# A change to a kernel

A Trainium2 kernel in raw Bass. Each change is traced through the code before it is run; then its result is given, and at the end why.

## The inputs

From the reference program:

~~~python
D_MODEL = 2048
BATCH = 1
SEQ = 256
DEPTH = 1
HEAD_DIM = 128
N_HEADS_SB = (D_MODEL // HEAD_DIM) // 2
N_HEADS_DSA = (D_MODEL // HEAD_DIM) - N_HEADS_SB
SB_WIDTH = N_HEADS_SB * HEAD_DIM
DSA_WIDTH = N_HEADS_DSA * HEAD_DIM
IDX_HEADS = 16
IDX_DIM = 64
TOPK_MAX = 256
ROPE_THETA = 500000.0
ROPE_FRACTION = 4
D_FF = 5504
CONV_WIDTH = 3
Q_BLOCK = 128
EPS = 1e-6
NEG_BIG = -1e30
COL_SIZES = (
    SB_WIDTH, SB_WIDTH, SB_WIDTH,
    DSA_WIDTH, HEAD_DIM, HEAD_DIM,
    IDX_HEADS * IDX_DIM, IDX_DIM,
    IDX_HEADS,
)
IN_COLS = sum(COL_SIZES)
SPLIT_POINTS = tuple(int(v) for v in np.cumsum(COL_SIZES)[:-1])
_first_inputs = first_inputs
_narrow_inputs = first_inputs
DEPTH_2 = 2
CHUNK = 64
A_HEADS = 6
A_DIM = A_HEADS * HEAD_DIM
B_HEADS = 6
B_Q_LORA = 512
B_KV_LORA = 256
B_NOPE = 128
B_ROPE = 64
B_V = 128
B_DIM = B_HEADS * B_V
ROPE_THETA_2 = 10000.0
C_HEADS = 4
C_QK = 64
C_V = 2 * C_QK
C_DIM = C_HEADS * C_V
REL_BUCKETS = 32
REL_MAX_DIST = 128
def setup_inputs(seed=0):
    out = dict(first_inputs(seed))
    for name, value in second_inputs(seed + 1).items():
        if name != "x":
            out[name + "_2"] = value
    return out
def setup_inputs(seed=0):
    import zlib
    import numpy as np
    out = dict(_drawn_inputs(seed))
    spreads = {}
    factors = {'norm_g_2': 8.0,
     'b_forget_2': 4.833,
     'mla_q_norm_g_2': 8.0,
     'w_uq_2': 4.701,
     'mla_kv_norm_g_2': 8.0,
     'w_ukv_2': 3.452,
     'lambda_q1_2': 8.0,
     'lambda_k1_2': 8.0,
     'lambda_q2_2': 64.0,
     'lambda_k2_2': 64.0,
     'diff_subln_g_2': 8.0,
     'rel_bias_2': 2.907,
     'final_norm_g_2': 8.795}
    for name, (base, spread) in spreads.items():
        noise = np.random.default_rng([zlib.crc32(name.encode()), seed]).standard_normal(out[name].shape)
        drawn = base * np.exp(spread * noise) if base else spread * noise
        out[name] = __import__('jax').numpy.asarray(drawn.astype(out[name].dtype))
    for name, factor in factors.items():
        out[name] = (out[name] * factor).astype(out[name].dtype)
    return out
~~~

## The kernel

This version passes the check below. Parts that the changes do not touch are left out, as marked.

~~~python
from contextlib import ExitStack
import numpy as np
import concourse.bass as bass
from concourse import mybir
F32 = mybir.dt.float32
F32R = mybir.dt.float32r
I32 = mybir.dt.int32
ALU = mybir.AluOpType
ACT = mybir.ActivationFunctionType
AX = mybir.AxisListType
P = 128
T = 256
# ... lines 13 to 68 left out
def build_program(nc, x, c, positions, w_ada, b_ada, norm1_g, w_in, sb_norm_g, dsa_norm_g, w_out, norm2_g,
# ... lines 70 to 76 left out
    with ctx:
# ... lines 78 to 98 left out
        PS = ctx.enter_context(nc.psum_tensor("PS", [P, 8, 512], F32))
        sems = {}
        def S(name):
            if name not in sems:
                sems[name] = ctx.enter_context(nc.semaphore(name))
            return sems[name]
# ... lines 105 to 250 left out
        def three_terms(pe, parts, hi_at, lo_at, first, last):
            def term(part, k, start=False, stop=False):
                bank, o, lh, ll, wh, wl, *stationary = part
# ... lines 254 to 258 left out
            for part in parts:
                term(part, 0, start=first and part[0] not in seen)
                seen.add(part[0])
                term(part, 1)
            pe.wait_ge(S("lo_done"), lo_at)
            left = [part[0] for part in parts]
            for part in parts:
                left.remove(part[0])
                mm = term(part, 2, stop=last and part[0] not in left)
# ... lines 268 to 316 left out
        def ada_reduce(pe, u, bank=7):
# ... lines 318 to 346 left out
        def ada_out(dve, u, bank=7):
# ... lines 348 to 357 left out
        def ada_kts(part, s8):
            if part == 3:
                return range(12 + s8, 13 + s8) if s8 < 4 else range(0)
            return range(4 * part + s8 // 2, 4 * part + s8 // 2 + s8 % 2)
# ... lines 362 to 364 left out
        def chunk_sp(sp, ph, it, par, n=None, ada=None):
# ... lines 366 to 407 left out
        def first_hooks(who, prep, lead=3):
# ... lines 409 to 419 left out
        def head_sp(sp, i):
            c, s = HEAD[i]
            slot_sp(sp, first_pieces[c], prod["w_in"].g0 + i, s)
        def head_hi(act, q):
            hi(act, prod["w_in"].g0 + q // 2, 0, 4, q % 2, 2 * 496)
        def head_lo(dve, q):
            lo(dve, prod["w_in"].g0 + q // 2, 0, q % 2, 2 * 496)
# ... lines 427 to 503 left out
        def piece_pe(pe, pc, after, stat=None):
# ... lines 505 to 939 left out
        def prep_w_in(who, tally):
            def go(eng, kp):
                if who == "pe":
                    if kp < 7:
                        ge(eng, S("h_dve"), kp)
# ... lines 945 to 954 left out
        def prep_x(who, l, scale, tally):
            x0 = 8 + 8 * l
            def go(eng, kp):
                if who == "pe":
                    eng.wait_ge(S("x_add"), x0 + 2 * (kp // 2 + 1))
                    if kp in (2, 3):
                        eng.wait_ge(S("h_dve"), tally.at("ts") - 1)
# ... lines 962 to 975 left out
        def late_x(who, prep, add=None):
# ... lines 977 to 982 left out
        def turn_split(eng, who, kp, tally, src, scale, bias, bank=None, ft=None, dst=None):
# ... lines 984 to 986 left out
            if who == "pe":
                if bank is None:
                    ge(eng, S("h_dve"), t0 - 3)
# ... lines 990 to 996 left out
            if who == "dve":
# ... lines 998 to 1004 left out
                op.then_inc(S("h_dve"), 1)
            elif who == "act":
                eng.wait_ge(S("h_dve"), t0 + 1)
# ... lines 1008 to 1011 left out
        def input_norm(who, l, tally, chain=None):
# ... lines 1013 to 1037 left out
            def bias_pe(eng):
                eng.wait_ge(S("rel_in"), 32)
                eng.wait_ge(S("h_dve"), tally.at("ts"))
# ... lines 1041 to 1059 left out
        def turn(eng, who, jobs, tally, bank=None):
# ... lines 1061 to 1222 left out
        def rope(eng, chain, view, start, heads, pitch, off, half, cos, sin, tmp):
            def part(o):
# ... lines 1225 to 1228 left out
            x1, x2 = part(0), part(half)
# ... lines 1230 to 1342 left out
        def run_up(eng, who, prep, stat=None, tally=None):
# ... lines 1344 to 1397 left out
            for i in range(2):
                for part in range(4):
                    pair(i * 4 + (part + 1), (0, 1), ada=(i + 10, part))
# ... lines 1401 to 1560 left out
        def ix_dve(dve, gi, part, chain):
# ... lines 1562 to 1566 left out
            for i in heads[part * half:(part + 1) * half]:
# ... lines 1568 to 1576 left out
            if part:
# ... lines 1578 to 1648 left out
        def block1_beside(eng, who, tally, chain=None):
# ... lines 1650 to 1662 left out
            for gi in range(len(IXG)):
# ... lines 1664 to 1668 left out
                else:
                    for part in range(2):
                        at(t + 4 + part, lambda e, gi=gi, part=part: ix_dve(e, gi, part, chain))
# ... lines 1672 to 1805 left out
        def part(col, per, t, hf, r=slice(0, P)):
# ... lines 1807 to 1811 left out
        def fox_jobs(l):
# ... lines 1813 to 1823 left out
            return [dict(qk=lambda hf, i=i: [(part(AQ, 6, i, hf), upto(AQ, 6, 6 + i, hf))],
# ... lines 1825 to 1837 left out
        def diff_jobs(l):
            jobs = []
            for i in range(4):
                for s in range(2):
                    r = slice(64 * s, 64 * s + 64)
                    job = dict(qk=lambda hf, i=i, r=r: [(part(CQ, 4, i, hf, r), upto(CQ, 4, 4 + i, hf, r))],
# ... lines 1844 to 1893 left out
        def block2_beside(eng, who, l, tally, chain=None):
# ... lines 1895 to 1905 left out
            for part, t in (("act", 21), ("dve", 22), ("act_scale", 23), ("pe", 24)):
                if part.startswith(who):
                    at(t, lambda part=part: latent_norm(eng, part, l, tally, chain))
# ... lines 1909 to 1946 left out
        def scale_row(eng, who, l, tally):
            if who == "pe":
                eng.wait_ge(S("osc_diag"), l + 1)
                eng.wait_ge(S("h_dve"), tally.at("ts"))
# ... lines 1951 to 1954 left out
                eng.wait_ge(S("osc_row"), l + 1)
        def rope_q(dve, l, chain):
            evicted(dve, pieces[l][6])
            rp = CST[:, C_ROPE:C_ROPE + P].rearrange("p (h i) -> p h i", h=2)
            rope(dve, chain, QR, 0, 6, 64, 0, 32, rp[:, :, 0:32], rp[:, :, 32:64], WK[:, 0:1536])\
                .then_inc(S("rope_q"), 1)
        def block2_tail(eng, who, l, tally, chain=None):
            def go(e, kt):
                if who == "dve" and kt == 2:
                    diff_scale(e, l, chain)
                for k in range(2):
                    if kt == (4 if who == "pe" else 7) + k:
                        if who == "pe" and k == 0:
                            e.wait_ge(S("dn_out"), l + 1)
                        turn(e, who, [merged2_turns(l)[k]], tally, 7)
            return go
        def att2_turns_b():
            return [(lambda j, h: QR[:, h, j * P:(j + 1) * P], tiles(QR, 0, P, 2), 2, None),
                    (lambda j, h: QR[:, h, T:T + P], tiles(QR, T, P, 1), 1, None),
                    (lambda j, h: KXv[:, h, :], tiles(KXv, 0, P, 1), 1, None)]
        def merged2_turns(l):
            return [(lambda j, h, k=k: b2(h, CQ + (2 * k + j) * P),
                     MT[:, 12 + 2 * k:14 + 2 * k, :].rearrange("p j (h x) -> p j h x", h=2), 2,
                     [SUBC[:, l:l + 1]] * 2) for k in range(2)]
        def merged2(kt):
            return AD[:, 1024 + kt * T:1024 + (kt + 1) * T] if isinstance(kt, int) else \
                AD[:, bass.ds(kt * T + 1024, T)]
        def ffn_src(kt):
            return BIG[:, kt * T:(kt + 1) * T] if isinstance(kt, int) else BIG[:, bass.ds(kt * T, T)]
        def merged1_src(kt):
            return merged1(kt)
        def latent_split(eng, who, l, kp, tally):
            col = lambda kt: BCQ + kt * P
            sc = lambda kt: (PV[:, V_MQ + 4 * l + kt:V_MQ + 4 * l + kt + 1] if kt < 4 else
                             PV[:, V_MK + 2 * l + kt - 4:V_MK + 2 * l + kt - 3])
            turn_split(eng, who, kp, tally, lambda j, h: b2(h, col(2 * kp + j)), sc, None,
                       dst=tuple(t[:, kp * 512:(kp + 1) * 512] for t in (LATHI, LATLO)))
        def latent_norm(eng, part, l, tally, chain=None):
            at = [0, 512, 1024, 1280]
            parts = [(b2(h, c, n), WK[:, at[i]:at[i] + n])
                     for i, (c, n, h) in enumerate(((BCQ, 512, 0), (BCQ, 512, 1), (BCKV, 256, 0), (BCKV, 256, 1)))]
            if part == "act":
                evicted(eng, pieces[l][1])
            if part in ("act", "dve", "pe"):
                k = rms(eng, part, parts, [512, 512, 256, 256], tally, chain)
            if part == "act_scale":
                eng.wait_ge(S("rm_r"), tally.at("rm"))
                for h in range(2):
                    op = eng.activation(b2(h, BCQ, 512), b2(h, BCQ, 512), ACT.Copy, scale=ST[:, 24 + h:25 + h])
                op.then_inc(S("ln_act"), 1)
            elif part == "dve":
                for h in range(2):
                    op = eng.tensor_scalar(b2(h, BCKV, 256), b2(h, BCKV, 256), ST[:, 26 + h:27 + h], None, ALU.mult)
                op.then_inc(S("ln_dve"), 1)
            elif part == "pe":
                eng.wait_ge(S("ln_act"), l + 1)
                eng.wait_ge(S("ln_dve"), l + 1)
        def diff_stats(eng, who, l, tally, chain=None):
            parts = [(b2(h, CQ + i * P), WK[:, (4 * h + i) * P:(4 * h + i + 1) * P]) for h in range(2) for i in range(4)]
            rms(eng, who, parts, [P] * 8, tally, chain)
        def diff_scale(dve, l, chain):
            for h in range(2):
                v = b2(h, CQ, 512).rearrange("p (a x) -> p a x", a=4)
                op = dve.tensor_tensor(v, v, ST[:, 24 + 4 * h:28 + 4 * h].unsqueeze(2).broadcast_to((P, 4, P)),
                                       ALU.mult)
            chain(op)
            evicted(dve, pieces[l][-1])
            for h in range(2):
                op = dve.tensor_tensor(b2(h, CQ, 512), b2(h, CQ, 512), b2(h, CG, 512), ALU.mult)
            op.then_inc(S("dn_out"), 1)
        WEV1 = prod["w_in"].c0 + 11
        NSET, NLATE = 11, 12
        block = ctx.enter_context(nc.Block())
        @block.sync
        def _(sp):
            ty = Tally()
            sp.dma_start(TR0[:, 0:16], c.rearrange("a (p k) -> p (a k)", p=P)).then_inc(S("c_in"), 16)
            for u in range(4):
                for kt in range(KT):
                    ada_load(sp, u, kt)
# ... lines 2035 to 2042 stand in the diff
            head_sp(sp, 10)
            head_sp(sp, 11)
            for m in range(4):
                ada_load(sp, *mac_of(m))
            block1_input(sp, "sp", None)
            gate_row_out(sp, "sp", 0)
            def gate1_in(sp, i):
                if i == 7:
                    sp.wait_ge(S("ds_full"), 4)
                    for half in range(2):
                        gate_row_in(sp, 0, half, GROW1[half])
            kout(sp, "sp", "w_out", w_out[0], 16, None, ty, macs=MAC_OUT, order=W_OUT_ORDER, early=gate1_in)
            run_up(sp, "sp", None)
            for i in range(4):
                down_load(sp, i)
            sp.wait_ge(S("ada_red"), 12)
            gate_row_out(sp, "sp", 1)
            for half in range(2):
                gate_row_in(sp, 1, half, GROW2[half])
            sp.wait_ge(S("rel_w"), 16)
            sp.dma_start(AD[:, 1024:1024 + D], final_norm_g.rearrange("(a n) -> a n", a=1).broadcast_to((P, D)))\
              .then_inc(S("fin_in"), 16)
            ra = rel_dram.ap()
            toeplitz = bass.AP(tensor=ra.tensor, offset=0, ap=[[1, P], [REL, 4], [1, T]])
            sp.dma_start(AD[:, 3072:4096].rearrange("p (a k) -> p a k", a=4), toeplitz).then_inc(S("rel_in"), 16)
            sp.dma_start(AD[:, 4096:4096 + P], table[:, C_FLIP:C_FLIP + P]).then_inc(S("rel_in"), 16)
            kout(sp, "sp", "w_down", w_down[0], FT, None, ty, ahead=range(4))
            for l in range(2):
                block2_input(sp, "sp", l)
                kout(sp, "sp", f"w_out_2{l}", w_out_2[l], 16, None, ty)
            sp.wait_ge(S("st_hi"), 16 + 2 * FT + 32 + 17)
            sp.dma_start(WK[:, 0:D], final_norm_g_2.rearrange("(a n) -> a n", a=1).broadcast_to((P, D)))\
              .then_inc(S("fin_in"), 16)
            for h, o, by_act, by_dve in ((0, 0, 1, 0), (0, 1024, 2, 1), (1, 1024, 2, 3), (1, 0, 3, 3)):
                sp.wait_ge(S("y_act"), by_act)
                ge(sp, S("y_dve"), by_dve)
                sp.dma_start(out[0, h * P:(h + 1) * P, o:o + 1024], Xv[:, h, o:o + 1024]).then_inc(S("y_out"), 16)
            sp.wait_ge(S("y_out"), 64)
        @block.scalar
        def _(act):
            ty = Tally()
            chain = Chain(act, S("act_chain"))
            act.wait_ge(S("c_in"), 16)
            act.activation(TR0[:, 32:48], TR0[:, 0:16], ACT.Exp, scale=-1.0).then_inc(S("c_exp"), 1)
            rows = BIG[:, 2 * D:2 * D + 6 * P].rearrange("p (t x) -> p t x", t=6)
            act.dma_start(CST[:, :], table[:, 0:C_W]).then_inc(S("set_in"), 16)
            o = 0
            for vec, n in ((norm1_g[0], 16), (sb_norm_g[0], 8), (dsa_norm_g[0], 8), (norm2_g[0], 16),
                           (norm_g_2.rearrange("l n -> (l n)"), 32), (mla_q_norm_g_2.rearrange("l n -> (l n)"), 8),
                           (mla_kv_norm_g_2.rearrange("l n -> (l n)"), 4),
                           (diff_subln_g_2.rearrange("l n -> (l n)"), 2), (final_norm_g, 16)):
                act.dma_start(rows[o:o + n, 0, :], vec.rearrange("(r x) -> r x", x=P)).then_inc(S("set_in"), 16)
                o += n
            act.dma_start(rows[0:96, 5, :], b_ada[0].rearrange("(r x) -> r x", x=P)).then_inc(S("set_in"), 16)
            act.wait_ge(S("x_in"), 32)
            prep_norm(act, "act", ty, chain)
            with nc.allow_non_contiguous_dma(reason="256 positions"):
                act.dma_start(TR0[:, 16:18].bitcast(I32), positions.rearrange("a (h p) -> p (a h)", p=P))\
                  .then_inc(S("set_late"), 16)
            act.dma_start(rows[0:2 * FT, 1, :], conv_b[0].rearrange("(r x) -> r x", x=P)).then_inc(S("set_late"), 16)
            for i in range(3):
                act.dma_start(rows[0:2 * FT, 2 + i, :], conv_w[0, i].rearrange("(r x) -> r x", x=P))\
                  .then_inc(S("set_late"), 16)
            for i, v in enumerate((lambda_q1_2, lambda_k1_2, lambda_q2_2, lambda_k2_2)):
                act.dma_start(WK[0:1, 1536 + i * P:1536 + (i + 1) * P], v.rearrange("l n -> (l n)").rearrange("(a n) -> a n", a=1))\
                  .then_inc(S("set_late"), 16)
            act.dma_start(TR0[0:32, 20:24], rel_bias_2).then_inc(S("set_late"), 16)
            act.dma_start(WK[0:32, 2304:2304 + REL], onehot).then_inc(S("set_late"), 16)
            act.dma_start(BFG, b_forget_2.rearrange("l n -> (l n)").rearrange("(a n) -> a n", a=1)
# ... lines 2112 to 2118 stand in the diff
                        act.activation(TRIG[:, 1], TR0[:, 48:96].rearrange("p (h i) -> p h i", h=2), ACT.Sin)
                        act.activation(TRIG[:, 0], TR0[:, 96:144].rearrange("p (h i) -> p h i", h=2), ACT.Sin)\
# ... lines 2121 to 2129 stand in the diff
            block1_input(act, "act", block1_beside(act, "act", ty))
            stick_breaking_start(act, "act", ty)
            kout(act, "act", "w_out", w_out[0], 16, merged1_src, ty, order=W_OUT_ORDER, ahead=(0, 1, 8, 9),
                 early=stick_breaking_rest(act, "act", ty), wait=stick_breaking_rows("act"),
                 beside=lambda e, kt: rms_x_squares(e, 0, 0, b1_junk) if kt == 8 else None)
            up_hi(act, 0)
            up_hi(act, 1)
            prep_norm(act, "act", ty, chain, x0=0, before_scale=lambda e: (up_hi(e, 2), up_hi(e, 3)))
            act.wait_ge(S("scol"), 5)
            run_up(act, "act", prep_turn("act", None, None, ty))
            prep = prep_x("act", 0, None, ty)
            kout(act, "act", "w_down", w_down[0], FT, ffn_src, ty, ahead=(0, 1),
                 wait=lambda e, kt: e.wait_ge(S("ff_out"), kt // 2 + 1), beside=early_x("act", 0, prep, None))
            for l in range(2):
                block2_input(act, "act", l, first=late_x("act", prep), second=input_norm("act", l, ty, chain),
                             beside=block2_beside(act, "act", l, ty))
                turned(act, ty)
                out2_start(act, "act", l, ty)
                prep = prep_x("act", 1, None, ty)
                kout(act, "act", f"w_out_2{l}", w_out_2[l], 16, merged2, ty, beside=early_x("act", 1, prep, None) if l == 0
                     else lambda e, kt: (rms_x_squares(e, 24, 0, xn_junk), ty.add("rm_sq", 4)) if kt == 8 else None,
                     early=block2_tail(act, "act", l, ty), ahead=(0, 1, 2), split_ahead=(0, 1),
                     wait=lambda e, kt, l=l: turned(e, ty) if kt == 12 else
                     e.wait_ge(S("gated2"), 2 * l + 1 + kt // 6) if kt in (0, 6) else None)
            final_tail(act, "act", ty)
        @block.vector
        def _(dve):
            ty = Tally()
            chain = Chain(dve, S("dve_chain"))
            dve.wait_ge(S("c_exp"), 1)
            e = TR0[:, 32:48]
            chain(dve.tensor_scalar(e, e, 1.0, None, ALU.add))
            chain(dve.reciprocal(e, e))
            dve.tensor_tensor(CS, TR0[:, 0:16], e, ALU.mult).then_inc(S("c_silu"), 1)
            dve.wait_ge(S("c_silu"), 1)
            dve.wait_ge(S("x_in"), 32)
            prep_norm(dve, "dve", ty, chain)
            dve.wait_ge(S("set_in"), 16 * NSET)
            dve.wait_ge(S("par_mm"), 1)
            dve.tensor_copy(PV[:, 0:V_CB], PS[:, 6, 0:V_CB])
            dve.tensor_copy(BADA[:, :], PS[:, 4, 384:480]).then_inc(S("par_out"), 1)
            dve.wait_ge(S("par_out"), 1)
            def later_parameters():
                dve.wait_ge(S("set_late"), 16 * NLATE)
                dve.wait_ge(S("par_mm"), 2)
                dve.tensor_copy(PV[:, V_CB:V_W], PS[:, 5, 0:V_W - V_CB])
                dve.tensor_scalar(WK[0:4, 1024:1024 + REL], PS[0:4, 4, 0:REL], 8.0, None, ALU.mult)\
                   .then_inc(S("rel_t"), 1)
                dve.tensor_tensor(PV[:, V_NG:V_NG + 16], PV[:, V_NG:V_NG + 16], PV[:, V_FN:V_FN + 16], ALU.mult)
                for l in range(2):
                    op = dve.tensor_scalar(SUBC[:, l:l + 1], PV[:, V_SL + l:V_SL + l + 1], 1.0 - LAM0[l], None, ALU.mult)
                chain(op)
            def angles():
                ang = TR0[:, 48:96].rearrange("p (h i) -> p h i", h=2)
                rnd = TR0[:, 96:144].rearrange("p (h i) -> p h i", h=2)
                pos = TR0[:, 18:20]
                chain(dve.tensor_copy(pos, TR0[:, 16:18].bitcast(I32)))
                for h in range(2):
                    op = dve.tensor_scalar(ang[:, h], CST[:, C_INV:C_INV + 24], pos[:, h:h + 1], None, ALU.mult)
                chain(op)
                chain(dve.tensor_scalar(rnd, ang, float(1 / (2 * np.pi)), 12582912.0, ALU.mult, ALU.add))
                chain(dve.tensor_scalar(rnd, rnd, 12582912.0, None, ALU.subtract))
                two_pi, parts = 2 * np.pi, []
                for bits in (5, 16, 40):
                    part = float(np.float32(np.floor(two_pi * 2.0 ** bits) / 2.0 ** bits)) if bits < 40 else float(two_pi)
                    parts.append(part)
                    two_pi -= part
                for part in parts:
                    chain(dve.scalar_tensor_tensor(ang, rnd, -part, ang, ALU.mult, ALU.add))
                chain(dve.tensor_scalar(ang, ang, 3.1415925, -3.1415925, ALU.min, ALU.max))
                chain(dve.scalar_tensor_tensor(rnd, ang, -1.0, ang, ALU.mult, ALU.max))
                dve.tensor_scalar(rnd, rnd, -1.0, float(np.pi / 2), ALU.mult, ALU.add).then_inc(S("ang"), 1)
                for l in range(2):
                    for z in range(2):
                        q, k = (WK[0:1, 1536 + (2 * z + s) * P + 64 * l:1600 + (2 * z + s) * P + 64 * l] for s in range(2))
                        o = q
                        op = dve.tensor_tensor_reduce(o, q, k, 1.0, 0.0, ALU.mult, ALU.add,
                                                      TR0[0:1, 144 + 2 * z + l:145 + 2 * z + l])
                op.then_inc(S("lam_dot"), 1)
            def lambdas():
                dve.wait_ge(S("lam_exp"), 1)
                chain(dve.tensor_tensor(TR0[0:1, 28:30], TR0[0:1, 26:28], TR0[0:1, 24:26], ALU.subtract))
                for l in range(2):
                    op = dve.tensor_scalar(TR0[0:1, 28 + l:29 + l], TR0[0:1, 28 + l:29 + l], LAM0[l], None, ALU.subtract)
                op.then_inc(S("lam_row"), 1)
            prep = prep_w_in("dve", ty)
            for s in range(4):
                for q in range(max(6 * s - 2, 0), 6 * s):
                    head_lo(dve, q)
# ... lines 2219 to 2227 stand in the diff
                ada_out(dve, s)
                dve.wait_ge(S("ada_out"), s + 1)
                dve.scalar_tensor_tensor(SCOL[:, 4 * s:4 * s + 4], MODC[:, 16 + 4 * s:20 + 4 * s], 1.0,
                                         PV[:, V_N1 + 4 * s:V_N1 + 4 * s + 4], ALU.add, ALU.mult).then_inc(S("scol"), 1)
# ... lines 2232 to 2238 stand in the diff
            for q in (22, 23):
                head_lo(dve, q)
                head_mac(dve, q)
            dve.wait_ge(S("rel_w"), 16)
            block1_input(dve, "dve", block1_beside(dve, "dve", ty, chain))
            stick_breaking_start(dve, "dve", ty)
            def add_out(e, kt):
                if kt == 1:
                    kout_add(e, "dve", "w_out", 16, 0, ty, True, GROW1, 32)
                if kt == 6:
                    ada_out(e, 8, 1)
            kout(dve, "dve", "w_out", w_out[0], 16, merged1_src, ty, macs=MAC_OUT, beside=add_out, order=W_OUT_ORDER,
                 ahead=(0, 8, 9), early=stick_breaking_rest(dve, "dve", ty, chain), wait=stick_breaking_rows("dve"))
            kout_add(dve, "dve", "w_out", 16, 1, ty, True, GROW1, 32, own_last=True, between=lambda e: up_lo(e, 0))
            ada_out(dve, 9, 2)
            dve.wait_ge(S("ada_out"), 10)
            dve.scalar_tensor_tensor(SCOL, MODC[:, 64:80], 1.0, PV[:, V_N2:V_N2 + 16], ALU.add, ALU.mult)\
               .then_inc(S("scol"), 1)
            dve.wait_ge(S("scol"), 5)
            dve.wait_ge(S("x_add"), 8)
            prep_norm(dve, "dve", ty, chain, x0=0)
            run_up(dve, "dve", prep_turn("dve", lambda kt: SCOL[:, kt:kt + 1], lambda kt: MODC[:, 48 + kt:49 + kt], ty),
                   stat=ty.at("ts"))
            ffn_dve_gate(dve, 21, 1)
            prep = prep_x("dve", 0, lambda kt: PV[:, V_NG + kt:V_NG + kt + 1], ty)
            kout(dve, "dve", "w_down", w_down[0], FT, ffn_src, ty, ahead=(0,),
                 beside=early_x("dve", 0, prep, lambda e: kout_add(e, "dve", "w_down", FT, 0, ty, True, GROW2)))
            add = lambda e: kout_add(e, "dve", "w_down", FT, 1, ty, True, GROW2)
            def gains(i):
                if i == 0:
                    dve.wait_ge(S("fin_in"), 32)
                final_gain(dve, i % 2, i // 2, ty.add("rm_sq"), ty)
            for l in range(2):
                block2_input(dve, "dve", l, first=late_x("dve", prep, add), second=input_norm("dve", l, ty, chain),
                             beside=block2_beside(dve, "dve", l, ty, chain))
                out2_start(dve, "dve", l, ty, chain)
                prep = prep_x("dve", 1, lambda kt: PV[:, V_NG + 16 + kt:V_NG + 17 + kt], ty)
                first = lambda e, l=l: kout_add(e, "dve", f"w_out_2{l}", 16, 0, ty, False)
                add = lambda e, l=l: kout_add(e, "dve", f"w_out_2{l}", 16, 1, ty, False)
                kout(dve, "dve", f"w_out_2{l}", w_out_2[l], 16, merged2, ty, beside=early_x("dve", 1, prep, first) if l == 0
                     else lambda e, kt, first=first: first(e) if kt == 1 else gains(kt - 10) if 10 <= kt < 14 else None,
                     early=block2_tail(dve, "dve", l, ty, chain), ahead=(0, 1), split_ahead=(0, 1))
            final_tail(dve, "dve", ty, chain)
        @block.gpsimd
        def _(pool):
            ty = Tally()
            chain = Chain(pool, S("pool_chain"))
            pool.memset(KX[:, :], 0.0).then_inc(S("kx_zero"), 1)
            prep = prep_turn("pool", None, None, ty)
            for kp in range(8):
                prep(pool, kp)
            for z in range(2):
                kout_add(pool, "pool", "w_out", 16, z, ty, True, own_last=z == 1)
            run_up(pool, "pool", prep, stat=ty.at("ts"), tally=ty)
            kout_add(pool, "pool", "w_down", FT, 0, ty, True)
            for l in range(2):
                prep = prep_x("pool", l, None, ty)
                for kp in range(8):
                    if kp == 4 and l == 0:
                        kout_add(pool, "pool", "w_down", FT, 1, ty, True)
                    prep(pool, kp)
                for kp in range(3):
                    latent_split(pool, "pool", l, kp, ty)
                rp = CST[:, C_ROPE:C_ROPE + P].rearrange("p (h i) -> p h i", h=2)
                evicted(pool, pieces[l][1])
                chain(rope(pool, chain, B2, BKR, 1, 64, 0, 32, rp[:, :, 0:32], rp[:, :, 32:64], WK[:, 1536:1792]))
                for z in range(2):
                    op = pool.tensor_copy(KXv[:, :, 64 * z:64 * z + 64], B2[:, :, BKR:BKR + 64])
                op.then_inc(S("rope_k"), 1)
                pool.wait_ge(S("sm_o_out"), outputs(8 + 20 * l + 12))
                pool.wait_ge(S("silu"), 6 * l + 3)
                pool.tensor_tensor(AD[:, 1024:2560], tiles2(AQ, 6, 0, 6), tiles2(AG, 6, 0, 6), ALU.mult).then_inc(S("gated2"), 1)
                pool.wait_ge(S("silu"), 6 * l + 6)
                pool.tensor_tensor(AD[:, 2560:4096].rearrange("p (z n) -> p z n", z=2), B2[:, :, BCQ:BCQ + 768],
                                   tiles2(AG, 6, 6, 6).rearrange("p (z n) -> p z n", z=2), ALU.mult).then_inc(S("gated2"), 1)
        @block.tensor
        def _(pe):
            ty = Tally()
            for kt in range(8):
                ada_matvec(pe, 0, kt)
            pe.wait_ge(S("set_in"), 16 * NSET)
            rows = BIG[:, 2 * D:2 * D + 6 * P].rearrange("p (t x) -> p t x", t=6)
            pe.transpose(PS[:, 6, 0:V_CB], rows[0:V_CB, 0, :], CST[0:V_CB, C_ID:C_ID + V_CB])
            pe.transpose(PS[:, 4, 384:480], rows[0:96, 5, :], CST[0:96, C_ID:C_ID + 96]).then_inc(S("par_mm"), 1)
            for kt in range(8, 13):
                ada_matvec(pe, 0, kt)
            prep_norm(pe, "pe", ty)
            normed(pe, 2)
            pe.wait_ge(S("par_out"), 1)
            prep = prep_w_in("pe", ty)
            def later_parameters():
                pe.wait_ge(S("set_late"), 16 * NLATE)
                for i in range(4):
                    pe.transpose(PS[:, 5, 86 * i:86 * i + 86], rows[0:86, i + 1, :], CST[0:86, C_ID:C_ID + 86])
                pe.matmul(PS[0:4, 4, 0:REL], TR0[0:32, 20:24], WK[0:32, 2304:2304 + REL], start=True, stop=True)\
                  .then_inc(S("par_mm"), 1)
            prep(pe, 0)
            for kt in range(13, KT):
                ada_matvec(pe, 0, kt)
            ada_columns(pe, 0)
            for s in range(4):
                prep(pe, 2 * s + 1)
                for i in range(6):
# ... lines 2342 to 2358 stand in the diff
            block1_input(pe, "pe", block1_beside(pe, "pe", ty))
            stick_breaking_start(pe, "pe", ty)
            def reduce_8(e, kt):
                if kt == 4:
                    e.wait_ge(S("x_gated"), 4)
                    ada_reduce(e, 8, 1)
            kout(pe, "pe", "w_out", w_out[0], 16, None, ty, beside=reduce_8, order=W_OUT_ORDER,
                 early=stick_breaking_rest(pe, "pe", ty))
            ada_reduce(pe, 9, 2)
            keep_busy(pe, 3, 9)
            pe.wait_ge(S("ada_out"), 10)
            prep_norm(pe, "pe", ty)
            normed(pe, 3)
            run_up(pe, "pe", prep_turn("pe", None, None, ty), stat=ty.at("ts"))
            keep_busy(pe, 7, 5)
            pe.wait_ge(S("ff_conv"), UPN)
            stat = ty.at("ts")
            prep = prep_x("pe", 0, None, ty)
            kout(pe, "pe", "w_down", w_down[0], FT, None, ty, beside=early_x("pe", 0, prep, None))
            for l in range(2):
                base = ty.at("ts") + 4
                block2_input(pe, "pe", l, first=late_x("pe", prep), second=input_norm("pe", l, ty),
                             beside=block2_beside(pe, "pe", l, ty), stat=stat, lat_stat=lambda base=base: base)
                stat = ty.at("ts")
                prep = prep_x("pe", 1, None, ty)
                kout(pe, "pe", f"w_out_2{l}", w_out_2[l], 16, None, ty, second=lambda e: turned(e, ty),
                     beside=early_x("pe", 1, prep, None) if l == 0 else None, early=block2_tail(pe, "pe", l, ty),
                     first_banks=(lambda e, l=l: evicted(e, pieces[l][-1]), lambda e, l=l: evicted(e, pieces[l][-2])),
                     final=l == 1)
_NAMES = ["x", "c", "positions", "w_ada", "b_ada", "norm1_g", "w_in", "sb_norm_g", "dsa_norm_g", "w_out", "norm2_g",
          "w_up", "conv_w", "conv_b", "w_down", "final_norm_g", "norm_g_2", "w_in_2", "b_forget_2", "mla_q_norm_g_2",
          "w_uq_2", "mla_kv_norm_g_2", "w_ukv_2", "lambda_q1_2", "lambda_k1_2", "lambda_q2_2", "lambda_k2_2",
          "diff_subln_g_2", "rel_bias_2", "w_out_2", "final_norm_g_2"]
def kernel(**inputs):
    import concourse.bacc as bacc
    from concourse.bass_utils import run_bass_kernel_spmd
    nc = bacc.Bacc("TRN2", target_bir_lowering=False, num_devices=1)
    table, onehot = constants()
    arrays = {name: np.ascontiguousarray(inputs[name]) for name in _NAMES}
    arrays["table"], arrays["onehot"] = table, onehot
    args = {name: nc.dram_tensor(name, a.shape, mybir.dt.from_np(a.dtype), kind="ExternalInput").ap()
            for name, a in arrays.items()}
    args["out"] = nc.dram_tensor("out", (1, T, D), F32, kind="ExternalOutput").ap()
    build_program(nc, **args)
    result = run_bass_kernel_spmd(nc, [arrays], core_ids=[0])
    return result.results[0]["out"]
~~~

## The check

Each version is built for the chip and then run in the instruction-level simulator with its race detector on. The run must end, and the outputs must be finite and agree with the reference within bounds. A version can fail by a data race, a semaphore race, a deadlock, NaN or inf, wrong values, a read of memory that it has not written, or a refusal by the build. The simulator fills memory that was never written with NaN and refuses most reads of bytes that still belong to an earlier tile.

## Change 1, to the kernel above

~~~diff
--- before.py
+++ after.py
@@ -2035,8 +2035,10 @@
                     if u == 0 and kt in (1, 4):
                         h = kt // 4
                         sp.dma_start(Xv[:, h, :], x[0, h * P:(h + 1) * P, :]).then_inc(S("x_in"), 16)
-                    if kt == 9 or kt in (12, 15) and u < 3:
-                        head_sp(sp, 3 * u + kt // 3 - 3)
+                    if u and kt in (2, 7):
+                        head_sp(sp, 3 * u - (2 if kt == 2 else 1))
+                    if kt == 15:
+                        head_sp(sp, 3 * u)
                     if u == 2 and kt == 8:
                         sp.wait_ge(S("rel_t"), 1)
                         sp.dma_start(rel_dram.ap(), WK[0:4, 1024:1024 + REL]).then_inc(S("rel_w"), 16)
@@ -2112,7 +2114,7 @@
                          .broadcast_to((P, 12))).then_inc(S("set_late"), 16)
             prep = prep_w_in("act", ty)
             for s in range(4):
-                for q in range(max(6 * s - 2, 0), 6 * s + 2):
+                for q in range(max(6 * s - 2, 0), 6 * s + 1):
                     head_hi(act, q)
                     if q == 5:
                         act.wait_ge(S("ang"), 1)
@@ -2121,9 +2123,11 @@
                            .then_inc(S("trig"), 1)
                         act.wait_ge(S("lam_dot"), 1)
                         act.activation(TR0[0:1, 24:28], TR0[0:1, 144:148], ACT.Exp).then_inc(S("lam_exp"), 1)
-                for z in range(2):
-                    prep(act, 2 * s + z)
-                    head_hi(act, 6 * s + 2 + z)
+                prep(act, 2 * s)
+                head_hi(act, 6 * s + 1)
+                prep(act, 2 * s + 1)
+                for q in (6 * s + 2, 6 * s + 3):
+                    head_hi(act, q)
             for q in (22, 23):
                 head_hi(act, q)
             head_out(act, 0)
@@ -2219,9 +2223,7 @@
                 if s == 1:
                     angles()
                     lambdas()
-                for q in range(6 * s, 6 * s + 2):
-                    head_lo(dve, q)
-                if s == 1:
+                if s == 2:
                     dve.wait_ge(S("lam_mm"), 1)
                     dve.tensor_copy(NLAM, PS[:, 6, 480:482]).then_inc(S("lam_out"), 1)
                 ada_rows(dve, s)
@@ -2232,7 +2234,9 @@
                 dve.wait_ge(S("scol"), s + 1)
                 for z in range(2):
                     prep(dve, 2 * s + z)
-                    head_lo(dve, 6 * s + 2 + z)
+                    head_lo(dve, 6 * s + z)
+                for q in (6 * s + 2, 6 * s + 3):
+                    head_lo(dve, q)
                 if s == 0:
                     later_parameters()
             head_mac(dve, 21)
@@ -2342,17 +2346,18 @@
                     head_pe(pe, 6 * s + i)
                     if s == 0 and i == 1:
                         later_parameters()
-                    if s == 0 and i == 3:
+                    if s == 1 and i == 3:
                         pe.wait_ge(S("rel_t"), 1)
                         pe.wait_ge(S("lam_row"), 1)
-                        pe.wait_ge(S("h_dve"), 2)
+                        pe.wait_ge(S("h_dve"), 4)
                         pe.matmul(PS[:, 6, 480:482], ones[0:1, :], TR0[0:1, 28:30], start=True, stop=True)\
                           .then_inc(S("lam_mm"), 1)
                         pe.wait_ge(S("lam_out"), 1)
-                    if s < 3 and i < 4:
-                        if i == 3:
-                            prep(pe, 2 * s + 2)
-                        for kt in range(4 * i, 4 * i + 4):
+                    if s < 3 and i == 3:
+                        prep(pe, 2 * s + 2)
+                    if s < 3 and i in (0, 2, 3, 4):
+                        part = max(i - 1, 0)
+                        for kt in range(4 * part, 4 * part + 4):
                             ada_matvec(pe, s + 1, kt)
                     if s < 3 and i == 4:
                         ada_columns(pe, s + 1)
~~~

### Trace

1. Hunks in order.
 - SP: `head_sp` calls move among the `ada_load` calls (weight slots).
 - ACT, first: the leading `head_hi` range ends at `6*s + 1`.
 - ACT, second: `prep(act, 2*s)`, then hi `6s+1`, then `prep(act, 2*s+1)`, then hi `6s+2`, `6s+3`.
 - DVE, first: two leading `head_lo` go; the `lam_mm` wait and `NLAM` copy (PS bank 6, columns 480:482) move from s=1 to s=2.
 - DVE, second: `head_lo` `6s`, `6s+1` each follow one of the two preps in turn, then `6s+2`, `6s+3`.
 - PE: the lambda matmul moves from (s=0, i=3) to (s=1, i=3) with `h_dve` 4; `ada_matvec` groups move from i=0..3 to i=0,2,3,4.

2. Index coverage.
 - SP: u=0 gives chunk 0; u=1 gives 1, 2, 3; u=2 gives 4, 5, 6; u=3 gives 7, 8, 9. Chunks 10 and 11 follow. The order stays ascending.
 - ACT: s=0 gives hi 0, 1, 2, 3; s=1 gives 4, 5, 6, 7, 8, 9; s=3 gives 16 to 21; then 22, 23.
 - DVE: s=0 gives lo 0 to 3; s=1 gives 4, 5, then 6 to 9; s=3 gives 16 to 21; then 22, 23.
 - PE: i=0,2,3,4 give `part` 0, 1, 2, 3, so kt 0..15 once each. At i=4 the last group precedes `ada_columns(pe, s + 1)`. Nothing is lost or doubled.

3. Does s=0 start? PE issues `prep(pe, 0)`, the remaining u=0 matvecs and `ada_columns(pe, 0)` before the loop, then `prep(pe, 1)`, which has `ge(eng, S("h_dve"), kp)` with 1. DVE does `ada_rows(0)`, `ada_out(0)`, prep 0, lo 0. ACT does hi 0, prep 0, hi 1. PE's `head_pe(0)` needs lo 0, which needs chunk 0, loaded after `ada_load(0,15)`. `head_pe(1)` needs lo 1, after DVE prep 1, whose PE transpose has been issued. No circle.

4. Can SP starve PE? Chunk 1 follows `ada_load(1,2)`, and PE needs it at i=2 after matvecs (1,0..3). Chunk 2 follows load (1,7); PE needs it at i=4 after (1,8..11). Chunk 3 follows (1,15), which PE consumes at s=0, i=4, before `head_pe(6)`. Each demand comes after PE has consumed, or may still consume, the loads standing in front, so a short ring does not close a circle here. Slot waits are in left-out lines; lo of the older chunks advances on DVE without those later chunks.

5. Does `sp.wait_ge(S("rel_t"), 1)` at u=2, kt=8 close a circle? `rel_t` comes from DVE `later_parameters()` after lo 0..3, needing `par_mm` 2, which PE sends after `head_pe(1)`. These need chunks 0 and 1 only. By this wait SP has issued chunks 0..5, the same set as before.

6. The lambda handshake. PE at s=1, i=3 has finished issuing `head_pe(9)`, then waits `rel_t`, `lam_row`, `h_dve` 4, and after the matmul `lam_out`. DVE sends `lam_row` at the start of s=1, after lo 4, 5 and ACT's `lam_exp`. ACT does that at q=5, before hi 6. `h_dve` 4 means DVE preps 0..3. Prep 3 has its transposes from `prep(pe, 3)` at the top of s=1.

7. DVE must reach `lam_mm` at s=2 while PE is blocked. It first does prep 3, lo 7, 8, 9, then lo 10, 11. Lo 10 and 11 need chunk 5, loaded at u=2, kt=7. PE has by then executed matvecs (2,0..3) at i=0 and (2,4..7) at i=2, so those loads do not need the blocked PE. ACT reaches hi 10, 11 before hi 12. Products 10 and 11 are only two past `head_pe(9)`; the old handshake had lo 7 against `head_pe(3)`, four ahead, so a split ring that served that distance serves this. The handshake ends.

8. `ada_rows(dve, 1)` and `ada_out(dve, 1)` must finish without the handshake: matvecs (1,12..15) and `ada_columns(1)` run at s=0, i=4, after `head_pe(4)`, whose lo 4 precedes `ada_rows(1)` on DVE. Then `prep(pe, 3)` waits for `h_dve` 3, DVE prep 2, reachable. `ada_rows(2)` follows the `NLAM` copy, and PE then delivers (2,8..15). Closed.

9. Bank 6 hazard of the lambda matmul. DVE's use of prep 3 is closed by `h_dve` 4. Might ACT still be reading prep 3? `head_pe(9)` needs lo 9, after hi 9, which stands after `prep(act, 3)` on ACT. The next transposes, `prep(pe, 4)`, stand after `pe.wait_ge(S("lam_out"), 1)`. The Trainium skill says two engines on one bank and quadrant collide; here they are ordered.

10. The removed waits at s=0, i=3 also included `rel_t`, which held `prep(pe, 2)` until DVE had read banks 4 and 5 in `later_parameters()`. Does anything now write those banks too early? `head_pe(4)` needs lo 4, queued behind those reads on DVE, whose queue the Trainium skill calls strict FIFO. Left are `prep(pe, 2)` and matvecs (1,8..11). The matvecs of this unit already straddle the bank 4 and 5 writes at i=1, so sharing a bank with them is improbable. For `prep`, the bank is in a left-out line. The printed wait `h_dve >= kp` demands that the immediately preceding prep be consumed, as a single bank would; the `h_dve` guard on the bank 6 matmul fits bank 6. No printed line puts it in 4 or 5, so this stays a residual risk, not a finding.

11. Reading `ada_rows(s)` against matvecs of s+1: `head_pe(6s)` now needs lo `6s`, which DVE issues after `ada_out(s)` and prep `2s`. The first new matvecs come behind it, so that order is stronger than before.

12. Late reads: `TR0[0:1, 28:30]` is written by `lambdas()` and released by `lam_row`; no printed line rewrites it before s=1, i=3. `NLAM` is now written at s=2, still before `block1_input`. All operands are unchanged and legal.

13. Forecast: the version should pass. The riskiest new access is `prep(pe, 2)` without the `rel_t` wait; the nearest closing evidence is `ge(eng, S("h_dve"), kp)`, pointing to one bank, with the left-out bank number undecided. A data race there ranks first among possible failures, then a hang from an unseen ring size.

Verdict before the run: it passes the check (chance of passing: 73 in 100).

### Result

The version failed with a data race.

~~~text
PsumBankConflict: PSUM bank conflict (core 0): PE WRITE(PS) and the earlier DVE READ(PS) both use PSUM bank 4, partitions 0-31, and nothing orders them: the earlier instruction is DVE instruction #32 and engine PE is only synchronized with DVE instructions through #30.
Prior Instruction I-4663 : DVE TensorScalarPtr out=[dt.float32@WK_set+1024:[[3072, 4], [1, 383]]] in=[dt.float32@PS_set+2048:[[4096, 4], [1, 383]], 8] op0=AluOpType.mult reverse0=False op1=AluOpType.bypass reverse1=False apply_transpose=False is_tensor_scalar_addr=False is_scalar_tensor_tensor=False is_tensor_tensor_scan=False negate_second_output=False  update:S[rel_t]++1
Current Instruction I-9137 :  PE Matmult wait:S[hi_done]>=5 out=[dt.float32@PS_set+2048:[[4096, 128], [1, 496]]] in=[dt.float32r@WHI_set:[[4096, 128], [1, 496]], dt.float32r@HH_set:[[4096, 128], [1, 128]]] start_tensor_calc=True stop_tensor_calc=False tile_size=(128, 128) tile_position=(0, 0) 
~~~

## Trying a fix

The DVE instruction named is #32, the `tensor_scalar` of `later_parameters()` that reads `PS[0:4, 4, 0:REL]` and raises `rel_t`. The PE Matmult writes 496 columns of bank 4 with a wait for `hi_done` >= 5, so it is likely the first term of `head_pe(4)`. Step 10 relied on lo 4, but `three_terms` waits for `lo_done` only after terms 0 and 1, and a start term already writes the bank. PE knows DVE only through #30. The change set this off by moving `pe.wait_ge(S("rel_t"), 1)` from s=0, i=3 to s=1, i=3. A repair can put the `rel_t` wait before `head_pe(4)`. It then also covers the bank 5 copy, which stands earlier on DVE. Only this wait returns; the lambda handshake stays at s=1.

~~~diff
--- before.py
+++ after.py
@@ -2347,6 +2347,7 @@
                     if s == 0 and i == 1:
                         later_parameters()
+                    if s == 0 and i == 3:
+                        pe.wait_ge(S("rel_t"), 1)
                     if s == 1 and i == 3:
-                        pe.wait_ge(S("rel_t"), 1)
                         pe.wait_ge(S("lam_row"), 1)
                         pe.wait_ge(S("h_dve"), 4)
~~~

The wait orders both DVE reads before any term of `head_pe(4)`. It should not hang: `head_pe(3)` already needs lo 3, and DVE's `later_parameters()` then needs only `set_late` and `par_mm` 2, which PE sends after `head_pe(1)`. The s=1 matmul stays behind this wait in PE order. The remaining risk is a second fault that the first one hid, chiefly in the moved lambda handshake or the slot rings in left-out lines. Chance of passing: 85 in 100.

The patched version passed the check.

The pass confirms that the `rel_t` wait at s=0, i=3 is enough with the lambda handshake left at s=1; the patched version was not run on a chip. The patch cures the fault, as the increment sits on the reading instruction. It gives up only the freedom of PE to run `prep(pe, 2)` and the matvecs behind it before that read. That the write belongs to `head_pe(4)` rests on left-out lines, as the try's "likely" says.

## Why change 1 failed

The rule comes from the race report and from the PSUM page of the Trainium skill: accesses by two engines to one bank and quadrant must be ordered. Before the change, the `rel_t` wait at s=0, i=3 supplied that order, and so did the `lam_row` wait beside it, whose increment DVE also sends only after the read. A chip is exposed too (not run): simultaneous access raises `PSUM_COLLISION` with mostly wrong reads, and an earlier write replaces the values the read needs.

The trace in hindsight. Step 10 went wrong. It asked about the right wait, the right banks and even the right head, then closed the question with "`head_pe(4)` needs lo 4, queued behind those reads on DVE". That took the lo wait to stand before every write of the head, while the printed `three_terms` holds back only the third term of each part.

A second sign was printed. The old lambda matmul reads `ones` and `TR0[0:1, 28:30]` and writes bank 6, so its neighbouring `rel_t` wait served none of its operands. Its remaining use on PE was to protect what DVE read before `rel_t`, namely banks 4 and 5.

Step 10 then left `prep(pe, 2)` as the residual risk, and the last step ranked it riskiest; the message names a matmul with `HH_set` and `WHI_set` instead. The recounted chunk and half indices of steps 2, 5 and 7 hold.

To carry over. When a wait moves later, find which of the instructions it used to precede is the first to touch the PSUM bank and quadrant whose access it covered, and see what orders the two now. In a split product, check which semaphore gates the first term, not the last.
